# A change to a kernel

A Trainium2 kernel in raw Bass. Each change is traced through the code before it is run; then its result is given, and at the end why.

## The inputs

From the reference program:

~~~python
D_MODEL = 1024
BATCH = 1
SEQ = 256
DEPTH = 1
MEM_LEN = 256
EPS = 1e-5
NEG = -1e30
RET_HEADS = 4
RET_DK = 64
RET_DV = 128
RET_CHUNK = 128
MOBA_HEADS = 8
MOBA_HD = 64
MOBA_BLOCK = 256
MOBA_TOPK = 3
MOBA_QCHUNK = 32
MEM_HEADS = 4
MEM_HD = 128
N_BRANCH = 3
N_EXPERTS = 32
TOP_K = 4
D_FF = D_MODEL
SWIGLU_LIMIT = 7.0
SWIGLU_ALPHA = 1.702
MOE_BLOCK = 256
RET_Q = RET_HEADS * RET_DK
RET_V = RET_HEADS * RET_DV
MOBA_W = MOBA_HEADS * MOBA_HD
MEM_W = MEM_HEADS * MEM_HD
IN_SPLITS = (RET_Q, RET_Q, RET_V, RET_V, MOBA_W, MOBA_W, MOBA_W, MEM_W, N_BRANCH * D_MODEL)
D_IN = sum(IN_SPLITS)
SPLIT_POINTS = tuple(int(v) for v in np.cumsum(IN_SPLITS)[:-1])
kernel_name = "hybrid_retention_moba_memory_moe"
_drawn_inputs = setup_inputs
def setup_inputs(seed: int = 0) -> dict:
    key = jax.random.key(seed)
    ks = jax.random.split(key, 24)
    f32 = jnp.float32
    def nrm(k, shape, fan_in):
        return jax.random.normal(k, shape, f32) * (fan_in ** -0.5)
    def gain(k, shape):
        return 1.0 + 0.02 * jax.random.normal(k, shape, f32)
    L = DEPTH
    return {
        "x": jax.random.normal(ks[0], (BATCH, SEQ, D_MODEL), f32),
        "mem": jax.random.normal(ks[1], (BATCH, MEM_LEN, D_MODEL), f32),
        "g_mix": gain(ks[2], (L, D_MODEL)),
        "w_in": nrm(ks[3], (L, D_MODEL, D_IN), D_MODEL),
        "b_gate": 0.01 * jax.random.normal(ks[4], (L, N_BRANCH * D_MODEL), f32),
        "g_ret_out": gain(ks[5], (L, RET_DV)),
        "g_moba_q": gain(ks[6], (L, MOBA_HD)),
        "g_moba_k": gain(ks[7], (L, MOBA_HD)),
        "g_mem": gain(ks[8], (L, D_MODEL)),
        "w_mem_kv": nrm(ks[9], (L, D_MODEL, 2 * MEM_W), D_MODEL),
        "g_mem_q": gain(ks[10], (L, MEM_HD)),
        "g_mem_k": gain(ks[11], (L, MEM_HD)),
        "w_br_ret": nrm(ks[12], (L, RET_V, D_MODEL), RET_V),
        "w_br_moba": nrm(ks[13], (L, MOBA_W, D_MODEL), MOBA_W),
        "w_br_mem": nrm(ks[14], (L, MEM_W, D_MODEL), MEM_W),
        "w_out": nrm(ks[15], (L, D_MODEL, D_MODEL), D_MODEL),
        "g_ffn": gain(ks[16], (L, D_MODEL)),
        "w_router": nrm(ks[17], (L, D_MODEL, N_EXPERTS), D_MODEL),
        "b_router": 0.01 * jax.random.normal(ks[18], (L, N_EXPERTS), f32),
        "w_mlp1": nrm(ks[19], (L, N_EXPERTS, D_MODEL, 2 * D_FF), D_MODEL),
        "b_mlp1": 0.01 * jax.random.normal(ks[20], (L, N_EXPERTS, 2 * D_FF), f32),
        "w_mlp2": nrm(ks[21], (L, N_EXPERTS, D_FF, D_MODEL), D_FF),
        "b_mlp2": 0.01 * jax.random.normal(ks[22], (L, N_EXPERTS, D_MODEL), f32),
    }
def setup_inputs(seed=0):
    import zlib
    import numpy as np
    out = dict(_drawn_inputs(seed))
    spreads = {}
    factors = {'b_gate': 3.87,
     'g_moba_q': 11.473,
     'g_moba_k': 2.851,
     'g_mem': 4.56,
     'g_mem_q': 2.995,
     'g_mem_k': 2.812,
     'b_mlp1': 21.599,
     'b_mlp2': 24.789,
     'g_ret_out': 5.028,
     'b_router': 3.814,
     'g_ffn': 2.829}
    for name, (base, spread) in spreads.items():
        noise = np.random.default_rng([zlib.crc32(name.encode()), seed]).standard_normal(out[name].shape)
        drawn = base * np.exp(spread * noise) if base else spread * noise
        out[name] = __import__('jax').numpy.asarray(drawn.astype(out[name].dtype))
    for name, factor in factors.items():
        out[name] = (out[name] * factor).astype(out[name].dtype)
    return out
~~~

## The kernel

This version passes the check below. Parts that the changes do not touch are left out, as marked.

~~~python
import concourse.bass as bass
from concourse import mybir
from contextlib import ExitStack
F32 = mybir.dt.float32
F32R = mybir.dt.float32r
I32 = mybir.dt.int32
U32 = mybir.dt.uint32
ALU = mybir.AluOpType
ACT = mybir.ActivationFunctionType
AX = mybir.AxisListType
P = 128
S = 256
TT = S // P
D = 1024
KC = D // P
EPS = 1e-5
RET_H, RET_DK, RET_DV = 4, 64, 128
MOBA_H, MOBA_HD = 8, 64
MEM_H, MEM_HD = 4, 128
NE = 32
# ... lines 21 to 27 left out
GROUPS = [("rqk", KC), ("mq", KC), ("mk", KC), ("cq", KC), ("ck", KC), ("rv", KC), ("cv", KC), ("mv", KC), ("rg", KC)]
GROUPS += [(f"gate{i}", KC) for i in range(6)]
BRANCH_ORDER = [(n, br) for n in range(2) for br in ("moba", "ret", "mem")]
GROUPS += [(f"br_{br}{n}", 4) for n, br in BRANCH_ORDER]
GROUPS += [(f"out{n}", KC) for n in range(2)]
GI = {name: i for i, (name, _) in enumerate(GROUPS)}
W_IN_COL = {"rqk": 0, "rv": 512, "rg": 1024, "mq": 1536, "mk": 2048, "mv": 2560, "cq": 3072,
            **{f"gate{i}": 3584 + 512 * i for i in range(6)}}
UNITS = [(g, hk) for g, (_, kc) in enumerate(GROUPS) for hk in range(kc // 4)]
N_MIX = len(UNITS)
UNITS_DONE = [sum(1 for (gg, _) in UNITS if gg <= g) for g in range(len(GROUPS))]
MIX_RING = 4
NATIVE_GROUPS = ("rqk",)
PIECES = ((0, 2), (2, 4), (4, 8))
PIECE_AT = [k0 for k0, _ in PIECES]
# ... lines 43 to 58 left out
USE = {load: n // SLOTS_N for n, load in enumerate(LOADS)}
# ... lines 60 to 68 stand in the diff
        return [("split", m) for i, m in enumerate(units) if i in which]
    def tasks(*keys):
# ... lines 71 to 77 stand in the diff
               "rv": tasks(*[("qT", "ck", t) for t in tiles]),
               "cv": tasks(("ret_o", 0), ("ret_s", 2), ("ret_s", 3))}
    steps = []
# ... lines 81 to 85 left out
    for s, g in enumerate(SLOTS):
        last = g == SLOTS[-1]
        steps += splits(GI[g] + 1) + splits(GI[g] + 2) if last else splits(GI[g] + 1, (0,))
        if 0 < s <= NH // 2:
            steps += [("exp", 2 * s - 1), ("sums", 2 * s - 2), ("sums", 2 * s - 1)]
# ... lines 91 to 99 stand in the diff
        if not last:
# ... lines 101 to 105 left out
        if g == "gate5":
            steps += tasks(*[("oT", "ret", t) for t in tiles])
# ... lines 108 to 115 stand in the diff
    steps += [("split", rest.pop(0)), ("split", rest.pop(0)), ("half", "out0")]
    steps += [("group", "out1")] + tasks(*[("xT", t, 0) for t in tiles])
    steps += [("half", "out1")] + tasks(*[("xT", t, 1) for t in tiles]) + tasks(("pos",))
    assert not rest and sorted(s[1] for s in steps if s[0] == "split") == SPLIT_UNITS
    return steps
LATE = [("cnt",), ("off",), ("tabT",), ("tab",)] + [("b2", t, n) for t in range(TT) for n in range(2)]
# ... lines 122 to 125 left out
NORMS = ["x", "mem", "mq", "mk", "cq", "ck", "ret0", "ret1", "x2"]
SQUARES = [2, 2, 1, 1, 1, 1, 1, 1, 4]
SUMS = [0, 0, 1, 1, 1, 1, 1, 1, 1]
# ... lines 129 to 135 stand in the diff
N_TASKS = len(TASKS)
def host_constants():
# ... lines 138 to 141 left out
    decay = np.zeros((P, RET_H, 384))
    for h in range(RET_H):
        lg = np.log1p(-np.exp2(-5.0 - h))
# ... lines 145 to 154 stand in the diff
    misc[:, 2 * P:3 * P] = 1.0
# ... lines 156 to 161 left out
    misc[NE:2 * NE, 4 * P + 64:4 * P + 96] = np.eye(NE)
# ... lines 163 to 169 stand in the diff
        def sem(name):
            return ctx.enter_context(nc.semaphore(name))
        def sb(name, shape, dt=F32, scope=ctx):
            return scope.enter_context(nc.sbuf_tensor(name, shape, dt))
        first = ExitStack()
        rest = [sb(f"rest{i}", [P, 2048], F32R, scope=first) for i in range(MIX_RING)]
        first.close()
        raw_pair = [sb(f"raw{i}", [P, 4096]) for i in range(MIX_RING // 2)]
        raw = [raw_pair[i // 2][:, 2048 * (i % 2):2048 * (i % 2) + 2048] for i in range(MIX_RING)]
        first = ExitStack()
# ... lines 180 to 182 left out
        X = sb("X", [P, TT, D])
        first = ExitStack()
# ... lines 185 to 187 left out
        first = ExitStack()
# ... lines 189 to 191 left out
        first = ExitStack()
# ... lines 193 to 195 left out
        misc = sb("misc", [P, MISC])
        ident, before, ones, slotn = (misc[:, i * P:(i + 1) * P] for i in range(4))
# ... lines 198 to 208 left out
        fcol = gains[:, 2 * KC:3 * KC]
# ... lines 210 to 215 stand in the diff
        v8 = sb("v8", [P, TT, 8])
# ... lines 217 to 233 left out
        mix = ExitStack()
        qTs = {g: sb(f"qT_{g}", [P, 4, S], scope=mix) for g in Q_GROUPS}
# ... lines 236 to 251 stand in the diff
        retS = [PT[i][:, 0:384] for i in range(2)]
# ... lines 253 to 255 left out
        hTf = PTs[:, :].rearrange("p (k s) -> p k s", s=S)
        y = hx
# ... lines 258 to 264 stand in the diff
        sb("branch_values", [P, 2048], scope=first)
# ... lines 266 to 273 left out
        b1s = sb("b1s", [P, FF2], F32R)
        prob_pair = sb("prob_raw", [P, 4096])
        SG = sb("SG", [P, TT, SL])
# ... lines 277 to 283 stand in the diff
        Y2 = ends[:, 1280:1792]
# ... lines 285 to 287 left out
        PS = ctx.enter_context(nc.psum_tensor("PS", [P, 4096], F32))
        banks = [PS[:, i * 512:(i + 1) * 512] for i in range(8)]
        pair = [PS[:, i * 1024:(i + 1) * 1024].rearrange("p (t n) -> p t n", t=TT) for i in range(2)]
        def bank(key):
            return banks[4 + TASKS[key] % 4]
        raw_in = [sem(f"raw_in{i}") for i in range(MIX_RING)]
        ring_in = [sem(f"ring_in{i}") for i in range(SLOTS_N)]
        x_half = [sem(f"x_half{t}") for t in range(TT)]
# ... lines 296 to 302 stand in the diff
        pair_free = [sem(f"pair_free{i}") for i in range(2)]
        bank_read = [sem(f"bank_read{i}") for i in range(4)]
# ... lines 305 to 307 left out
        max_done = sem("max_done")
        exp_done = sem("exp_done")
        rcp_done = sem("rcp_done")
# ... lines 311 to 313 left out
        silu_done = sem("silu_done")
# ... lines 315 to 322 left out
        part_high = sem("part_high")
# ... lines 324 to 327 left out
        zeroed = sem("zeroed")
# ... lines 329 to 346 left out
        def mix_high_part(m):
            return mix_hi[HI_SLOT[SPLIT_UNITS.index(m)]]
        def in_sbuf(eng, key):
            n = TASKS[key]
            eng.wait_ge(bank_read[n % 4], n // 4 + 1)
# ... lines 352 to 356 left out
        def read_sem(key):
            return bank_read[TASKS[key] % 4]
        def pair_sem(g):
            return pair_free[GI[g] % 2]
# ... lines 361 to 479 left out
        def _(pool):
# ... lines 481 to 485 left out
            for i in range(6):
                if i == 2:
                    load_router(pool)
                if i >= 2:
# ... lines 490 to 502 stand in the diff
        @block.scalar
        def _(act):
            def roots(name, count, n):
                i = NORMS.index(name)
                act.wait_ge(sq_done, sum(SQUARES[:i + 1]))
                if SUMS[i]:
                    act.wait_ge(ss_done, sum(SUMS[:i + 1]))
                act.activation(stat[:, 1, 16 * i:16 * i + count], stat[:, 0, 16 * i:16 * i + count], ACT.Sqrt,
                               bias=eps, scale=1.0 / n).then_inc(sd_done, 1)
            def head_roots(name, heads, n):
                i, e = NORMS.index(name), TT * (name == "ck")
                act.wait_ge(sq_done, sum(SQUARES[:i + 1]))
                act.wait_ge(ss_done, sum(SUMS[:i + 1]))
                act.wait_ge(eps2_done, 1 + (name == "ck"))
                for t in range(TT):
                    cols = slice(16 * i + t * heads, 16 * i + (t + 1) * heads)
                    ins = act.activation(stat[:, 1, cols], stat[:, 0, cols], ACT.Sqrt, bias=eps2[:, e + t:e + t + 1], scale=1.0 / n)
                ins.then_inc(sd_done, 1)
# ... lines 521 to 530 left out
            def mix_high(m):
                k = SPLIT_UNITS.index(m)
                act.wait_ge(raw_in[m % MIX_RING], 16 * (m // MIX_RING + (m % MIX_RING >= 2)))
                if HI_LAST[k] is not None:
# ... lines 535 to 541 stand in the diff
            act.wait_ge(hTf_done, len(PIECES))
            act.activation(hTh[:, :, :], hTf, ACT.Copy).then_inc(hTh_done, 1)
            for step in STEPS:
# ... lines 545 to 561 left out
                elif step[0] == "exp":
                    h = step[1]
                    b = bank(("sc", h))
                    act.wait_ge(max_done, 2 * h + 2)
                    pr = probs[h % 4]
# ... lines 567 to 573 stand in the diff
                elif step[0] == "group":
# ... lines 575 to 584 left out
                    if g in ("mq", "mk", "cq", "ck"):
                        act.wait_ge(unit_used, UNITS_DONE[GI[g]])
                        act.wait_ge(sq_done, sum(SQUARES[:NORMS.index(g)]))
                        act.activation(sq.rearrange("p (t n) -> p t n", t=TT), P2, ACT.Square).then_inc(sq_done, 1)
                        head_roots(g, MOBA_H if g[0] == "m" else MEM_H, MOBA_HD if g[0] == "m" else MEM_HD)
                    elif g in V:
# ... lines 591 to 599 stand in the diff
                        act.activation(rgs, V["rg"][:, :, :], ACT.Sigmoid).then_inc(sig_done, 1)
# ... lines 601 to 603 left out
                else:
                    key = step[1:]
                    kind, b = key[0], bank(key)
                    if kind == "ret_o":
                        hp = key[1]
# ... lines 609 to 627 stand in the diff
                        act.activation(hTh[:, 4 * n:4 * n + 4, t * P:(t + 1) * P], b.rearrange("p (c s) -> p c s", s=P),
                                       ACT.Copy).then_inc(part_high, 1)
# ... lines 630 to 641 left out
                    elif kind == "pos":
                        act.wait_ge(rout, RI["nv"])
                        for t in range(TT):
                            act.activation(e4[:, t, :], v8[:, t, 0:4], ACT.Exp, bias=nv[:, t:t + 1],
# ... lines 646 to 657 stand in the diff
                    act.wait_ge(sq_done, sum(SQUARES[:-1]) + TT * n + t)
                    act.activation(sq[:, 0:512], X[:, t, 512 * n:512 * n + 512], ACT.Square,
                                   accum_out=stat[:, 1, 8 + TT * n + t:9 + TT * n + t]).then_inc(sq_done, 1)
# ... lines 661 to 706 left out
        def _(dve):
            def linked(ins, s, value):
                ins.then_inc(s, 1)
                dve.wait_ge(s, value)
# ... lines 711 to 749 left out
            for step in STEPS:
# ... lines 751 to 755 left out
                if step[0] == "sums":
# ... lines 757 to 769 stand in the diff
                    P2 = pair[GI[g] % 2]
                    free = pair_sem(g)
                    rx = stat[:, 2, 0:TT]
# ... lines 773 to 781 stand in the diff
                        dve.wait_ge(memT_in, 16)
# ... lines 783 to 787 left out
                    if g in ("mq", "mk", "cq", "ck"):
# ... lines 789 to 791 left out
                        dve.tensor_reduce(stat[:, 0, 16 * i:16 * i + TT * heads], sq.rearrange("p (g d) -> p g d", d=hd),
# ... lines 793 to 799 stand in the diff
                                          r.rearrange("p (g o) -> p g o", o=1).to_broadcast([P, TT * heads, hd]),
                                          ALU.mult).then_inc(free, 1)
# ... lines 802 to 845 left out
                done = read_sem(key)
                blocks = b.rearrange("p (c s) -> p c s", s=P)
                if kind == "qT":
# ... lines 849 to 860 stand in the diff
                    if h == 0:
# ... lines 862 to 866 left out
                elif kind == "ret_o":
                    hp = key[1]
                    i = NORMS.index(f"ret{hp}")
                    dve.wait_ge(sq_done, sum(SQUARES[:i + 1]))
# ... lines 871 to 877 stand in the diff
                elif kind == "sc":
                    h = key[1]
# ... lines 880 to 911 stand in the diff
                    if kind == "yT":
                        n = key[1]
                        high_part, low_part = (p[:, 4 * n:4 * n + 4, t * P:(t + 1) * P] for p in (hTh, hTl))
# ... lines 915 to 920 stand in the diff
                        dve.tensor_tensor(low_part, blocks, high_part.bitcast(F32), ALU.subtract).then_inc(done, 1)
# ... lines 922 to 1078 left out
        def _(pe):
# ... lines 1080 to 1086 left out
            for step in STEPS:
                if step[0] in ("split", "exp", "sums", "silu", "gates"):
                    continue
                if step[0] in ("group", "half", "rest"):
                    g = step[1]
                    gi_, kc = GI[g], dict(GROUPS)[g]
                    if g == "mq":
# ... lines 1094 to 1108 stand in the diff
                    if g == "out0":
                        order = {"group": [(0, 0)], "rest": [(1, 0)], "half": [(0, 1), (1, 1)]}[step[0]]
                    if g == "out1":
                        order = [(int(step[0] == "half"), hk) for hk in units]
# ... lines 1113 to 1137 stand in the diff
                            mm.then_inc(row0_done, 1)
# ... lines 1139 to 1141 left out
                key = step[1:]
# ... lines 1143 to 1153 stand in the diff
                    pe.wait_ge(pair_sem(g), GI[g] // 2 + 1)
# ... lines 1155 to 1166 stand in the diff
                    for hh in range(2):
# ... lines 1168 to 1175 left out
                elif kind == "sc":
                    br, h = HEADS[key[1]]
                    gq, gk = ("mq", "mk") if br == "moba" else ("cq", "ck")
# ... lines 1179 to 1214 stand in the diff
                    mm = transposes(lambda c: y[:, t, nn * 512 + c * P:nn * 512 + (c + 1) * P])
# ... lines 1216 to 1430 left out
    cols = [arrays[n][0].reshape(KC, P).T for n in ("g_mix", "g_mem", "g_ffn")]
# ... lines 1432 to 1444 left out
~~~

## The check

Each version is built for the chip and then run in the instruction-level simulator with its race detector on. The run must end, and the outputs must be finite and agree with the reference within bounds. A version can fail by a data race, a semaphore race, a deadlock, NaN or inf, wrong values, a read of memory that it has not written, or a refusal by the build. The simulator fills memory that was never written with NaN and refuses most reads of bytes that still belong to an earlier tile.

## Change 1, to the kernel above

~~~diff
--- before.py
+++ after.py
@@ -60,9 +60,14 @@
 LAST_DOWN = [(len(LOADS) + v) % SLOTS_N for v in range(W2U)]
 assert not set(LAST_DOWN) & {SLOT[load] for load in LOADS[-IU:]}
 Q_GROUPS = ["rqk", "mq", "mk", "cq", "ck"]
+SCORE_COLS = [slice(0, P), slice(P, 384)]
+RQK_BANKS = (0, 1, 4, 5)
 HEADS = [("moba", h) for h in range(MOBA_H)] + [("mem", h) for h in range(MEM_H)]
 NH = len(HEADS)
 SLOTS = ["mv", "rg"] + [f"gate{i}" for i in range(6)]
+def out_block(a):
+    br, h = HEADS[a]
+    return (br, h // 2) if br == "moba" else (br, h)
 def schedule():
     def splits(g, which=(0, 1)):
         units = [m for m in SPLIT_UNITS if UNITS[m][0] == g]
@@ -71,7 +76,7 @@
         return [("task",) + key for key in keys]
     tiles = range(TT)
     between = {"rqk": [],
-               "mq": tasks(*[("qT", "rqk", t) for t in tiles]),
+               "mq": [],
                "mk": tasks(*[("qT", "mq", t) for t in tiles], ("ret_s", 0), ("ret_s", 1)),
                "cq": tasks(*[("qT", "mk", t) for t in tiles]),
                "ck": tasks(*[("qT", "cq", t) for t in tiles]),
@@ -91,9 +96,7 @@
         steps += [("group", g)]
         if g == "mv":
             steps += tasks(("ret_o", 1))
-        if g == "gate4":
-            steps += tasks(*[("oT", "moba", t) for t in tiles])
-        steps += tasks(*[("pv", a) for a in (2 * s - 4, 2 * s - 3) if 0 <= a < NH])
+        steps += tasks(*[("pv",) + key for key in dict.fromkeys(out_block(a) for a in (2 * s - 4, 2 * s - 3) if 0 <= a < NH)])
         steps += tasks(*[("pT", a) for a in (2 * s - 2, 2 * s - 1) if 0 <= a < NH])
         if g == "gate4":
             steps += [("silu",)]
@@ -108,8 +111,6 @@
     rest = SPLIT_UNITS[SPLIT_3 + 2:]
     for i, (n, br) in enumerate(BRANCH_ORDER):
         steps += [("split", rest.pop(0)), ("group", f"br_{br}{n}")]
-        if i == 0:
-            steps += tasks(*[("oT", "mem", t) for t in tiles])
         if i == 4:
             steps += tasks(*[("yT", 0, t) for t in tiles])
     steps += [("group", "out0")] + tasks(*[("yT", 1, t) for t in tiles]) + [("rest", "out0")]
@@ -129,7 +130,7 @@
 ROUTE = ["lg0", "lg1", "max0", "max1", "mi0", "mi1", "if", "oh0", "oh1", "m0", "m1", "nv", "rse", "w4", "ow0", "ow1",
          "g0", "g1", "g3", "n", "off", "offr", "s1", "s2", "s3", "t1", "t2", "u1", "u2", "u3", "si", "sz",
          "posi", "gi", "bsel", "it"]
-PARTS = [s[1:] for s in schedule() if s[0] == "task" and (s[1] in ("oT", "yT"))]
+PARTS = [s[1:] for s in schedule() if s[0] == "task" and s[1] in ("pv", "oT", "yT")]
 RI = {n: i + 1 for i, n in enumerate(ROUTE)}
 STEPS = schedule()
 TASKS = {s[1:]: n for n, s in enumerate([s for s in STEPS if s[0] == "task"])}
@@ -145,10 +146,10 @@
         d = np.where(diff >= 0, np.exp(np.maximum(diff, 0) * lg), 0.0) * RET_DK ** -0.5
         decay[:, h, 0:S] = d
         decay[:, h, S:384] = d[:, 0:P]
-    alibi = np.zeros((P, TT, S))
+    alibi = np.zeros((P, 384))
     for tt in range(TT):
-        dist = (i + P * tt) - t
-        alibi[:, tt, :] = np.where(dist >= 0, -dist, -1e33)
+        dist = (i + P * tt) - t[:, 0:P * (tt + 1)]
+        alibi[:, SCORE_COLS[tt]] = np.where(dist >= 0, -dist, -1e33)
     misc = np.zeros((P, MISC))
     misc[:, 0:P] = np.eye(P)
     misc[:, P:2 * P] = (i < i.T)
@@ -163,7 +164,7 @@
     for g in range(4):
         misc[NE * g:NE * (g + 1), 4 * P + 128:4 * P + 160] = np.eye(NE)
     f = np.float32
-    return decay.reshape(P, -1).astype(f), alibi.reshape(P, -1).astype(f), misc.astype(f)
+    return decay.reshape(P, -1).astype(f), alibi.astype(f), misc.astype(f)
 def build(nc, a, out):
     ctx = ExitStack()
     with ctx:
@@ -210,6 +211,7 @@
         qgain = gains[:, 3 * KC:]
         stat = sb("stat", [P, 3, 16 * len(NORMS)])
         eps2 = sb("eps2", [P, 2 * TT])
+        rx_sq = sb("rx_sq", [P, TT])
         smx = sb("smx", [P, 4, 2 * NH])
         spare = sb("spare", [1, 4])
         lg = sb("lg", [P, TT, NE])
@@ -236,16 +238,23 @@
         bg = sb("bg", [P, 2, 512], scope=mix)
         mix.close()
         mix = ExitStack()
-        oTp = {br: [sb(f"oT_{br}{p}", [P, 4, S], F32R, scope=mix) for p in range(2)] for br in ("moba", "ret", "mem")}
+        oT_homes = {(br, p): sb(f"oT_{br}{p}", [P, 4, S], F32R, scope=mix)
+                    for br, p in (("moba", 0), ("ret", 0), ("unused", 0), ("mem", 0), ("mem", 1), ("ret", 1))}
         mem = sb("mem", [P, TT, D], scope=mix)
         V = {g: sb(f"V_{g}", [P, TT, 512], scope=mix) for g in ("rv", "cv", "mv", "rg")}
         gates = sb("gates", [P, TT, 3 * D], scope=mix)
+        first = ExitStack()
+        oT_homes["moba", 1] = sb("oT_moba1", [P, 4, S], F32R, scope=first)
+        first.close()
+        oTp = {br: [oT_homes[br, p] for p in range(2)] for br in ("moba", "ret", "mem")}
         tq = [sb(f"tq{i}", [P, TT, 512], scope=mix) for i in range(2)]
         PTs = sb("PTs", [P, 2048], scope=mix)
         hTl = sb("hTl", [P, KC, S], F32R, scope=mix)
         PT = [PTs[:, i * 512:(i + 1) * 512] for i in range(4)]
-        o = {br: sb(f"o_{br}", [P, TT, 512], scope=mix) for br in ("ret", "mem", "moba")}
-        alibi = sb("alibi", [P, TT * S], scope=mix)
+        o_ret = sb("o_ret", [P, TT, 512], scope=mix)
+        inverse = sb("inverse", [P, 4, TT, P], scope=mix)
+        b2_rows = sb("b2_rows", [P, D], scope=mix)
+        alibi = sb("alibi", [P, 384], scope=mix)
         mix.close()
         probs = [hx[:, i // 2, (i % 2) * 512:(i % 2) * 512 + 512] for i in range(4)]
         decay = gates[:, 1, 3 * D - RET_H * 384:3 * D]
@@ -258,7 +267,7 @@
         xT = hx[:, :, :].rearrange("p t (k s) -> p (t k) s", s=S)
         memT = gates[:, 0, D:3 * D].rearrange("p (k s) -> p k s", s=S)
         warm_tile = tq[1][:, 0, 0:P]
-        b2s = o["moba"][0:NE, :, :].rearrange("p t n -> p (t n)")
+        b2s = b2_rows[0:NE, :]
         b1raw = PTs[0:64, :]
         merge_pair = [sb(f"merge_raw{i}", [P, 4096]) for i in range(2)]
         first = ExitStack()
@@ -277,7 +286,7 @@
         SS = sb("SS", [P, TT, 2 * SL])
         ST = sb("ST", [P, S])
         BL = sb("BL", [P, 4, SL], F32R)
-        ends = sb("b2_and_alibi", [P, 2048 + 1536 - 128 - 3 * 256])
+        ends = sb("b2_and_alibi", [P, 2048 + 1536 - 128 - 4 * 256 + 128])
         SS2 = ends[:, 0:256].rearrange("p (t s) -> p t s", t=TT)
         STL = ends[:, 256:768]
         AT2 = ends[:, 768:1280].rearrange("p (k s) -> p k s", s=SL)
@@ -296,7 +305,8 @@
         xT_in = [sem(f"xT_in{i}") for i in range(len(PIECES))]
         first_w, second_w = [sem(f"first_w{i}") for i in range(3)], [sem(f"second_w{i}") for i in range(2)]
         memT_in = sem("memT_in")
-        hTf_done, eps2_done = sem("hTf_done"), sem("eps2_done")
+        hTf_done, eps2_done, rx_sq_done = sem("hTf_done"), sem("eps2_done"), sem("rx_sq_done")
+        inverse_done = sem("inverse_done")
         mem_in, const_in, table_in, bcast_in, b1_in, b2_in = (sem(n) for n in ("mem_in", "const_in", "table_in", "bcast_in", "b1_in", "b2_in"))
         unit_used = sem("unit_used")
         task_done = sem("task_done")
@@ -490,13 +500,11 @@
                     pool.wait_ge(pair_sem(f"gate{i - 2}"), GI[f"gate{i - 2}"] // 2 + 1)
                 pool.dma_start(bg[:, i % 2, :], a["b_gate"][0:1, 512 * i:512 * i + 512].to_broadcast([P, 512])).then_inc(bias_in[i % 2], 16)
             pool.wait_ge(pair_sem("gate5"), GI["gate5"] // 2 + 1)
-            for t in range(TT):
-                pool.wait_ge(task_done, TASKS[("oT", "moba", t)] + 1)
             pool.dma_start(b2s, a["b_mlp2"][0]).then_inc(b2_in, 16)
             pool.dma_start(bsel[:, 0:NE], a["misc"][0:64, 4 * P + 64:4 * P + 64 + NE]).then_inc(b2_in, 16)
-            pool.memset(b1s[64:P, :].bitcast(F32), 0.0).then_inc(zeroed, 1)
             pool.wait_ge(silu_done, 2)
             pool.wait_ge(y_done, 4)
+            pool.memset(b1s[64:P, :].bitcast(F32), 0.0).then_inc(zeroed, 1)
             pool.wait_ge(b1l, 1)
             pool.wait_ge(zeroed, 1)
             pool.memset(BL[:, :].bitcast(F32), 0.0).then_inc(zeroed, 1)
@@ -535,7 +543,7 @@
                     act.wait_ge(unit_used, SPLIT_UNITS[HI_LAST[k]] + 1)
                 elif k >= SPLIT_3:
                     act.wait_ge(silu_done, 2)
-                    act.wait_ge(task_done, TASKS[("pv", MOBA_H - 1)] + 1)
+                    act.wait_ge(task_done, TASKS[("pv",) + out_block(MOBA_H - 1)] + 1)
                 act.activation(mix_high_part(m)[:, :], raw[m % MIX_RING][:, :], ACT.Copy).then_inc(wh_done, 1)
             act.wait_ge(warm, 1)
             load_table(ACT.Sqrt, 1)
@@ -567,7 +575,7 @@
                     if HEADS[h][0] == "mem" and h >= 4:
                         act.wait_ge(task_done, TASKS[("pT", h - 4)] + 1)
                     for it in range(TT):
-                        cols = slice(it * S, (it + 1) * S)
+                        cols = SCORE_COLS[it] if HEADS[h][0] == "moba" else slice(it * S, (it + 1) * S)
                         act.activation(pr[:, cols], (pr if HEADS[h][0] == "moba" else b)[:, cols], ACT.Exp,
                                        bias=smx[:, 1, 2 * h + it:2 * h + it + 1],
                                        accum_out=smx[:, 2, 2 * h + it:2 * h + it + 1]).then_inc(exp_done, 1)
@@ -591,9 +599,11 @@
                         act.wait_ge(unit_used, UNITS_DONE[GI[g]])
                         norm = NORMS.index("mem" if g == "cv" else "x")
                         act.wait_ge(rs_done, norm + 1)
+                        if g == "rv":
+                            act.wait_ge(rx_sq_done, 1)
                         for t in range(TT):
-                            ins = act.activation(V[g][:, t, :], P2[:, t, :], ACT.Copy,
-                                                 scale=stat[:, 2, 16 * norm + t:16 * norm + t + 1])
+                            scale = rx_sq[:, t:t + 1] if g == "rv" else stat[:, 2, 16 * norm + t:16 * norm + t + 1]
+                            ins = act.activation(V[g][:, t, :], P2[:, t, :], ACT.Copy, scale=scale)
                         ins.then_inc(pair_sem(g), 1)
                     elif g == "gate4":
                         act.wait_ge(pair_sem("rg"), GI["rg"] // 2 + 1)
@@ -609,19 +619,23 @@
                         act.wait_ge(task_done, TASKS[key] + 1)
                         act.wait_ge(sq_done, sum(SQUARES[:NORMS.index(f"ret{hp}")]))
                         act.activation(sq[:, 0:512], b, ACT.Square).then_inc(sq_done, 1)
-                        roots(f"ret{hp}", 2 * TT, RET_DV)
+                        head_roots(f"ret{hp}", 2, RET_DV)
                     elif kind == "pT":
                         h = key[1]
                         n = 384 if HEADS[h][0] == "moba" else 512
                         act.wait_ge(task_done, TASKS[key] + 1)
                         if h >= 4:
-                            act.wait_ge(task_done, TASKS[("pv", h - 4)] + 1)
+                            act.wait_ge(task_done, TASKS[("pv",) + out_block(h - 4)] + 1)
                         act.activation(PT[h % 4][:, 0:n], b[:, 0:n], ACT.Copy).then_inc(read_sem(key), 1)
+                    elif kind == "pv":
+                        br, c = key[1:]
+                        act.wait_ge(task_done, TASKS[key] + 1)
+                        act.activation(oTp[br][0][:, c, :], b[:, 0:S], ACT.Copy).then_inc(part_high, 1)
                     elif kind == "oT":
                         br, t = key[1:]
                         act.wait_ge(task_done, TASKS[key] + 1)
                         act.activation(oTp[br][0][:, :, t * P:(t + 1) * P], b.rearrange("p (c s) -> p c s", s=P), ACT.Copy,
-                                       scale=qgain[:, 4:5] if br == "ret" else 1.0).then_inc(part_high, 1)
+                                       scale=qgain[:, 4:5]).then_inc(part_high, 1)
                     elif kind == "yT":
                         n, t = key[1:]
                         act.wait_ge(task_done, TASKS[key] + 1)
@@ -646,12 +660,13 @@
                                            accum_out=se[:, t:t + 1]).then_inc(rexp, 1)
                         load_table(ACT.Sigmoid, 3)
                 if step == ("group", "br_moba0"):
-                    act.wait_ge(task_done, TASKS[("pv", NH - 1)] + 1)
+                    act.wait_ge(task_done, TASKS[("pv",) + out_block(NH - 1)] + 1)
                     for half in range(2):
                         act.dma_start(b1raw[32 * half:32 * half + 32, :], a["b_mlp1"][0]).then_inc(b1_in, 16)
                 if step == ("group", "br_mem1"):
                     load_table(ACT.Sqrt, 1)
                     act.wait_ge(b1_in, 32)
+                    act.wait_ge(unit_used, UNITS_DONE[GI["br_moba1"]])
                     act.activation(b1s[0:64, :], b1raw, ACT.Copy).then_inc(b1h, 1)
                 for n, t in {("half", "out0"): [(0, 0), (0, 1)], ("group", "out1"): [(1, 0)], ("task", "xT", 0, 1): [(1, 1)]}.get(step, []):
                     act.wait_ge(x2_done, TT * n + t + 1)
@@ -757,13 +772,21 @@
                     h = step[1]
                     cols = slice(2 * h, 2 * h + 2)
                     dve.wait_ge(exp_done, 2 * h + 2)
-                    dve.reciprocal(smx[:, 3, cols], smx[:, 2, cols])\
-                        .then_inc(rcp_done if HEADS[h][0] == "moba" else read_sem(("sc", h)), 1)
+                    if HEADS[h][0] == "moba":
+                        linked(dve.reciprocal(smx[:, 3, cols], smx[:, 2, cols]), rcp_done, h + 1)
+                    else:
+                        dve.reciprocal(smx[:, 3, cols], smx[:, 2, cols]).then_inc(read_sem(("sc", h)), 1)
+                        in_sbuf(dve, ("sc", h))
+                    if h >= 4:
+                        dve.wait_ge(task_done, TASKS[("pT", h - 4)] + 1)
+                    for it in range(TT):
+                        ins = dve.tensor_scalar(inverse[:, h % 4, it, :], ident, smx[:, 3, 2 * h + it:2 * h + it + 1], None, ALU.mult)
+                    ins.then_inc(inverse_done, 1)
                     continue
                 if step[0] == "silu":
                     dve.wait_ge(sig_done, 1)
                     linked(dve.tensor_tensor(V["rg"][:, :, :], V["rg"][:, :, :], rgs, ALU.mult), silu_done, 1)
-                    dve.tensor_tensor(o["ret"][:, :, :], o["ret"][:, :, :], V["rg"][:, :, :], ALU.mult).then_inc(silu_done, 1)
+                    dve.tensor_tensor(o_ret[:, :, :], o_ret[:, :, :], V["rg"][:, :, :], ALU.mult).then_inc(silu_done, 1)
                     continue
                 if step[0] in ("group", "half"):
                     g = step[1]
@@ -773,9 +796,12 @@
                     if g == "rqk":
                         dve.wait_ge(const_in, 16 * N_CONST)
                         row_roots("x")
+                        dve.tensor_tensor(rx_sq[:, :], rx, rx, ALU.mult).then_inc(rx_sq_done, 1)
                         dve.wait_ge(unit_used, UNITS_DONE[GI[g]])
-                        for t in range(TT):
-                            ins = dve.tensor_scalar(tq[0][:, t, :], P2[:, t, :], rx[:, t:t + 1], None, ALU.mult)
+                        for c in (0, 2):
+                            b = RQK_BANKS[c]
+                            ins = dve.tensor_copy(qTs[g][:, c:c + 2, :],
+                                                  PS[:, 512 * b:512 * b + 1024].rearrange("p (c n) -> p c n", c=2)[:, :, 0:S])
                         ins.then_inc(free, 1)
                     if g == "mq":
                         dve.wait_ge(hTl_done, 1)
@@ -793,7 +819,7 @@
                                           AX.X, ALU.add).then_inc(ss_done, 1)
                         r = reciprocal_roots(g, TT * heads)
                         q = Q_GROUPS.index(g)
-                        if q >= 2:
+                        if q >= 3:
                             dve.wait_ge(task_done, TASKS[("qT", Q_GROUPS[q - 2], 1)] + 1)
                         dve.tensor_tensor(tq[q % 2][:, :, :].rearrange("p t (h d) -> p (t h) d", d=hd),
                                           P2.rearrange("p t (h d) -> p (t h) d", d=hd),
@@ -849,12 +875,9 @@
                     g, t = key[1:]
                     dst = qTs[g][:, :, t * P:(t + 1) * P]
                     dve.wait_ge(task_done, TASKS[key] + 1)
-                    if g == "rqk":
-                        dve.tensor_copy(dst, blocks).then_inc(done, 1)
-                    else:
-                        c = ("mq", "mk", "cq", "ck").index(g)
-                        scale = {"mq": MOBA_HD ** -0.5, "cq": MEM_HD ** -0.5}.get(g, 1.0)
-                        dve.tensor_scalar(dst, blocks, qgain[:, c:c + 1], scale, ALU.mult, ALU.mult).then_inc(done, 1)
+                    c = ("mq", "mk", "cq", "ck").index(g)
+                    scale = {"mq": MOBA_HD ** -0.5, "cq": MEM_HD ** -0.5}.get(g, 1.0)
+                    dve.tensor_scalar(dst, blocks, qgain[:, c:c + 1], scale, ALU.mult, ALU.mult).then_inc(done, 1)
                 elif kind == "ret_s":
                     h = key[1]
                     dve.wait_ge(task_done, TASKS[key] + 1)
@@ -871,7 +894,7 @@
                     dve.tensor_reduce(stat[:, 0, 16 * i:16 * i + 4], sq[:, 0:512].rearrange("p (g d) -> p g d", d=RET_DV),
                                       AX.X, ALU.add).then_inc(ss_done, 1)
                     r = reciprocal_roots(f"ret{hp}", 4)
-                    dve.tensor_tensor(o["ret"][:, :, 256 * hp:256 * hp + 256].rearrange("p t (h d) -> p t h d", d=RET_DV),
+                    dve.tensor_tensor(o_ret[:, :, 256 * hp:256 * hp + 256].rearrange("p t (h d) -> p t h d", d=RET_DV),
                                       b.rearrange("p (t h d) -> p t h d", t=TT, d=RET_DV),
                                       r.rearrange("p (t h o) -> p t h o", t=TT, o=1).to_broadcast([P, TT, 2, RET_DV]),
                                       ALU.mult).then_inc(done, 1)
@@ -880,32 +903,26 @@
                     hh, moba = HEADS[h][1], HEADS[h][0] == "moba"
                     cols = slice(2 * h, 2 * h + 2)
                     dve.wait_ge(task_done, TASKS[key] + 1)
-                    src = b
                     if moba:
                         if h >= 4:
                             dve.wait_ge(task_done, TASKS[("pT", h - 4)] + 1)
-                        src = probs[h % 4]
                         if h == 0:
                             dve.wait_ge(alibi_in, 16)
-                        dve.scalar_tensor_tensor(src, alibi[:, :], 2.0 ** (-8.0 * (hh + 1) / MOBA_H), b, ALU.mult, ALU.add)\
+                        src = probs[h % 4]
+                        dve.scalar_tensor_tensor(src[:, 0:384], alibi[:, :], 2.0 ** (-8.0 * (hh + 1) / MOBA_H), b[:, 0:384], ALU.mult, ALU.add)\
                             .then_inc(done, 1)
                         in_sbuf(dve, key)
-                    linked(dve.tensor_reduce(smx[:, 0, cols], src.rearrange("p (t s) -> p t s", s=S), AX.X, ALU.max),
-                           max_done, 2 * h + 1)
-                    dve.tensor_scalar(smx[:, 1, cols], smx[:, 0, cols], -1.0, None, ALU.mult).then_inc(max_done, 1)
+                        for it in range(TT):
+                            dve.tensor_reduce(smx[:, 1, 2 * h + it:2 * h + it + 1], src[:, SCORE_COLS[it]], AX.X, ALU.max, negate=True)\
+                                .then_inc(max_done, 1)
+                    else:
+                        linked(dve.tensor_reduce(smx[:, 0, cols], b.rearrange("p (t s) -> p t s", s=S), AX.X, ALU.max),
+                               max_done, 2 * h + 1)
+                        dve.tensor_scalar(smx[:, 1, cols], smx[:, 0, cols], -1.0, None, ALU.mult).then_inc(max_done, 1)
                 elif kind == "pv":
-                    h = key[1]
-                    br, hh = HEADS[h]
-                    hd = MOBA_HD if br == "moba" else MEM_HD
-                    dve.wait_ge(task_done, TASKS[key] + 1)
-                    if br == "moba":
-                        dve.wait_ge(rcp_done, h + 1)
-                    else:
-                        in_sbuf(dve, ("sc", h))
-                    dve.tensor_tensor(o[br][:, :, hh * hd:(hh + 1) * hd],
-                                      b[:, 0:TT * hd].rearrange("p (t d) -> p t d", d=hd),
-                                      smx[:, 3, 2 * h:2 * h + 2].rearrange("p (t o) -> p t o", o=1).to_broadcast([P, TT, hd]),
-                                      ALU.mult).then_inc(done, 1)
+                    br, c = key[1:]
+                    dve.wait_ge(part_high, PARTS.index(key) + 1)
+                    dve.tensor_tensor(oTp[br][1][:, c, :], b[:, 0:S], oTp[br][0][:, c, :].bitcast(F32), ALU.subtract).then_inc(done, 1)
                 elif kind in ("oT", "yT"):
                     t = key[2]
                     dve.wait_ge(part_high, PARTS.index(key) + 1)
@@ -915,6 +932,7 @@
                     else:
                         high_part, low_part = (p[:, :, t * P:(t + 1) * P] for p in oTp[key[1]])
                     if key[1] == "ret":
+                        dve.wait_ge(pair_sem("gate5"), GI["gate5"] // 2 + 1)
                         dve.scalar_tensor_tensor(low_part, blocks, qgain[:, 4:5], high_part.bitcast(F32), ALU.mult, ALU.subtract)\
                             .then_inc(done, 1)
                     else:
@@ -1094,15 +1112,31 @@
                         pe.wait_ge(hTl_done, 1)
                     if g == "ck":
                         pe.wait_ge(hTl_done, 2)
+                    if g == "rqk":
+                        for k in range(KC):
+                            w = raw[k // 4][:, :].rearrange("p (k n) -> p k n", k=4)[:, k % 4, :]
+                            if k in PIECE_AT:
+                                pe.wait_ge(hTf_done, PIECE_AT.index(k) + 1)
+                            if k < 3:
+                                pe.wait_ge(first_w[k], 16)
+                            if k in (4, 6):
+                                pe.wait_ge(second_w[(k - 4) // 2], 16)
+                            for c in range(4):
+                                mm = pe.matmul(banks[RQK_BANKS[c]][:, 0:S], w[:, c * P:(c + 1) * P], hTf[:, k, :],
+                                               start=(k == 0), stop=(k == KC - 1))
+                            if k % 4 == 3:
+                                mm.then_inc(unit_used, 1)
+                        unit += 2
+                        continue
                     if g.startswith("br_"):
-                        for t in range(TT):
-                            in_sbuf(pe, ("oT", g[3:-1], t))
+                        br = g[3:-1]
+                        for c in range(TT if br == "ret" else 4):
+                            in_sbuf(pe, ("oT" if br == "ret" else "pv", br, c))
                     if g == "out0":
                         for t in range(TT):
                             in_sbuf(pe, ("yT", int(step[0] == "half"), t))
                     if gi_ >= 2 and step[0] == "group":
                         pe.wait_ge(pair_free[gi_ % 2], gi_ // 2)
-                    src = hTf
                     parts = oTp[g[3:-1]] if g.startswith("br_") else (mTh, mTl) if g in ("ck", "cv") else (hTh, hTl)
                     units = list(range(kc // 4))
                     order = [(t, hk) for hk in units for t in range(TT)]
@@ -1113,25 +1147,16 @@
                     for t, hk in order:
                         m = unit + hk
                         w = raw[m % MIX_RING][:, :].rearrange("p (k n) -> p k n", k=4)
-                        if t == 0 and g not in NATIVE_GROUPS:
+                        if t == 0:
                             pe.wait_ge(wl_done, SPLIT_UNITS.index(m) + 1)
                         for kk in range(4):
                             k = 4 * hk + kk
                             rows = slice(t * P, (t + 1) * P)
-                            if t == 0 and g in NATIVE_GROUPS and k in PIECE_AT:
-                                pe.wait_ge(hTf_done, PIECE_AT.index(k) + 1)
-                            if m == 0 and t == 0 and kk < 3:
-                                pe.wait_ge(first_w[kk], 16)
-                            if m == 1 and t == 0 and kk in (0, 2):
-                                pe.wait_ge(second_w[kk // 2], 16)
-                            if g in NATIVE_GROUPS:
-                                mm = pe.matmul(pair[gi_ % 2][:, t, :], src[:, k, rows], w[:, kk, :], start=(k == 0), stop=(k == kc - 1))
-                            else:
-                                wh = mix_high_part(m)[:, :].rearrange("p (k n) -> p k n", k=4)[:, kk, :]
-                                wl = rest[m % MIX_RING][:, :].rearrange("p (k n) -> p k n", k=4)[:, kk, :]
-                                pe.matmul(pair[gi_ % 2][:, t, :], parts[0][:, k, rows], wh, start=(k == 0), stop=False)
-                                pe.matmul(pair[gi_ % 2][:, t, :], parts[0][:, k, rows], wl, start=False, stop=False)
-                                mm = pe.matmul(pair[gi_ % 2][:, t, :], parts[1][:, k, rows], wh, start=False, stop=(k == kc - 1))
+                            wh = mix_high_part(m)[:, :].rearrange("p (k n) -> p k n", k=4)[:, kk, :]
+                            wl = rest[m % MIX_RING][:, :].rearrange("p (k n) -> p k n", k=4)[:, kk, :]
+                            pe.matmul(pair[gi_ % 2][:, t, :], parts[0][:, k, rows], wh, start=(k == 0), stop=False)
+                            pe.matmul(pair[gi_ % 2][:, t, :], parts[0][:, k, rows], wl, start=False, stop=False)
+                            mm = pe.matmul(pair[gi_ % 2][:, t, :], parts[1][:, k, rows], wh, start=False, stop=(k == kc - 1))
                         if t == 1:
                             mm.then_inc(unit_used, 1)
                         elif g == "out1" and hk == units[-1]:
@@ -1143,11 +1168,12 @@
                 kind, b, n = key[0], bank(key), TASKS[key]
                 if n >= 4:
                     pe.wait_ge(bank_read[n % 4], n // 4)
-                def transposes(src, rows=P, blocks=4):
-                    for c in range(blocks):
-                        mm = pe.transpose(b[0:P, c * P:(c + 1) * P], src(c), ident)
+                def transposes(src):
+                    for c in range(4):
+                        mm = pe.transpose(b[:, c * P:(c + 1) * P], src(c), ident)
                     return mm
-                if kind == "qT" and key[1:] == ("rqk", 0):
+                if kind == "qT" and key[1:] == ("mq", 0):
+                    pe.wait_ge(pair_sem("rqk"), 1)
                     pe.wait_ge(const_in, 16 * N_CONST)
                 if kind == "qT":
                     g, t = key[1:]
@@ -1155,12 +1181,18 @@
                     mm = transposes(lambda c: tq[Q_GROUPS.index(g) % 2][:, t, c * P:(c + 1) * P])
                 elif kind == "ret_s":
                     h = key[1]
-                    po, c = 64 * (h % 2), h // 2
-                    q, k = qTs["rqk"][po:po + 64, c, :], qTs["rqk"][po:po + 64, 2 + c, :]
-                    for t in range(TT):
-                        in_sbuf(pe, ("qT", "rqk", t))
-                    pe.matmul(b[:, 0:S], k[:, 0:P], q, start=True, stop=True)
-                    mm = pe.matmul(b[:, S:384], k[:, P:S], q[:, P:S], start=True, stop=True)
+                    if h % 2:
+                        continue
+                    pe.wait_ge(pair_sem("rqk"), 1)
+                    pe.wait_ge(bank_read[(n + 1) % 4], (n + 1) // 4)
+                    heads = [(slice(64 * i, 64 * i + 64), bank(("ret_s", h + i))) for i in range(2)]
+                    q, k = qTs["rqk"][:, h // 2, :], qTs["rqk"][:, 2 + h // 2, :]
+                    for rows, sc in heads:
+                        pe.matmul(sc[:, 0:S], k[rows, 0:P], q[rows, :], start=True, stop=True)
+                    for rows, sc in heads:
+                        mm = pe.matmul(sc[:, S:384], k[rows, P:S], q[rows, P:S], start=True, stop=True)
+                    mm.then_inc(task_done, 2)
+                    continue
                 elif kind == "ret_o":
                     hp = key[1]
                     pe.wait_ge(pair_sem("rv"), GI["rv"] // 2 + 1)
@@ -1179,36 +1211,44 @@
                     for t in range(TT):
                         in_sbuf(pe, ("qT", gq, t))
                         in_sbuf(pe, ("qT", gk, t))
-                    rows, c = (slice(64 * (h % 2), 64 * (h % 2) + 64), h // 2) if br == "moba" else (slice(0, P), h)
+                    if br == "moba" and h % 2:
+                        continue
+                    if br == "moba":
+                        pe.wait_ge(bank_read[(n + 1) % 4], (n + 1) // 4)
+                        heads = [(slice(64 * i, 64 * i + 64), bank(("sc", h + i))) for i in range(2)]
+                        for it in range(TT):
+                            for rows, sc in heads:
+                                mm = pe.matmul(sc[:, SCORE_COLS[it]], qTs[gq][rows, h // 2, it * P:(it + 1) * P],
+                                               qTs[gk][rows, h // 2, 0:(it + 1) * P], start=True, stop=True)
+                        mm.then_inc(task_done, 2)
+                        continue
                     for it in range(TT):
-                        mm = pe.matmul(b[:, it * S:(it + 1) * S], qTs[gq][rows, c, it * P:(it + 1) * P], qTs[gk][rows, c, :],
+                        mm = pe.matmul(b[:, it * S:(it + 1) * S], qTs[gq][:, h, it * P:(it + 1) * P], qTs[gk][:, h, :],
                                        start=True, stop=True)
                 elif kind == "pT":
                     h = key[1]
-                    pe.wait_ge(exp_done, 2 * h + 2)
-                    order = [(0, 0), (1, 0), (1, 1)] if HEADS[h][0] == "moba" else [(0, 0), (0, 1), (1, 0), (1, 1)]
-                    mm = transposes(lambda c: probs[h % 4][:, order[c][0] * S + order[c][1] * P:order[c][0] * S + (order[c][1] + 1) * P],
-                                    blocks=len(order))
+                    pe.wait_ge(inverse_done, h + 1)
+                    order = [(0, 0), (1, P), (1, S)] if HEADS[h][0] == "moba" else [(0, 0), (1, S), (0, P), (1, S + P)]
+                    for c, (it, col) in enumerate(order):
+                        mm = pe.matmul(b[:, c * P:(c + 1) * P], probs[h % 4][:, col:col + P], inverse[:, h % 4, it, :], start=True, stop=True)
                 elif kind == "pv":
-                    h = key[1]
-                    br, hh = HEADS[h]
-                    hd, vg = (MOBA_HD, "mv") if br == "moba" else (MEM_HD, "cv")
-                    in_sbuf(pe, ("pT", h))
+                    br, c = key[1:]
+                    vg = "mv" if br == "moba" else "cv"
+                    heads = [a for a in range(NH) if out_block(a) == (br, c)]
+                    for a in heads:
+                        in_sbuf(pe, ("pT", a))
                     pe.wait_ge(pair_sem(vg), GI[vg] // 2 + 1)
-                    order = [(0, 0), (1, 0), (1, 1)] if br == "moba" else [(0, 0), (0, 1), (1, 0), (1, 1)]
-                    for c, (it, jt) in enumerate(order):
-                        last = c + 1 == len(order) or order[c + 1][0] != it
-                        mm = pe.matmul(b[:, it * hd:(it + 1) * hd], PT[h % 4][:, c * P:(c + 1) * P], V[vg][:, jt, hh * hd:(hh + 1) * hd],
-                                       start=(jt == 0), stop=last)
+                    hd = MOBA_HD if br == "moba" else MEM_HD
+                    for jt in range(TT):
+                        q0 = P * jt if br == "moba" else 0
+                        for i, a in enumerate(heads):
+                            h = HEADS[a][1]
+                            mm = pe.matmul(b[i * hd:(i + 1) * hd, q0:S], V[vg][:, jt, h * hd:(h + 1) * hd],
+                                           PT[a % 4][:, jt * S:jt * S + S - q0], start=(jt == 0), stop=(jt == 1))
                 elif kind == "oT":
                     br, t = key[1:]
-                    if br == "ret":
-                        pe.wait_ge(silu_done, 2)
-                    else:
-                        for h in range(NH):
-                            if HEADS[h][0] == br:
-                                in_sbuf(pe, ("pv", h))
-                    mm = transposes(lambda c: o[br][:, t, c * P:(c + 1) * P])
+                    pe.wait_ge(silu_done, 2)
+                    mm = transposes(lambda c: o_ret[:, t, c * P:(c + 1) * P])
                 elif kind == "yT":
                     nn, t = key[1:]
                     pe.wait_ge(y_done, 2 * nn + 2)
~~~

### Trace

1. The diff in order.
   - New tables: `SCORE_COLS`, `RQK_BANKS = (0, 1, 4, 5)`, `out_block`.
   - Schedule: `qT rqk` and `oT moba`/`oT mem` tasks go. `pv` is keyed by output block, and `PARTS` gains `pv`.
   - Host: alibi shrinks to 384 columns.
   - Buffers: `rx_sq`, `inverse` and `b2_rows` are new. The `oT` homes are reordered, `oT_moba1` shares with `tq0`, and `ends` loses 128 columns.
   - Semaphores: `rx_sq_done` and `inverse_done`.
   - Pool: two waits go and the `b1s` memset moves.
   - ACT: score columns, rv scale, `head_roots` for ret, a `pv` copy, a new wait before `b1s`.
   - DVE: `sums` builds `inverse`, rqk is a plain copy, max is negated, `pv` is a subtract.
   - PE: transposed rqk, paired `ret_s`/`sc`, `pT` as a matmul, transposed `pv`.

2. rqk on PE. For k=0..7 and c=0..3, output is `banks[RQK_BANKS[c]][:, 0:S]`, contracting 128 rows, with w columns c*128 as output partitions. Each bank holds one group, start at k=0 and stop at k=7. `first_w` is waited at k=0,1,2, `second_w` at 4 and 6, `hTf_done` at 0, 2, 4. `unit_used` rises at k=3 and 7, giving 2, and `unit += 2` agrees. DVE reads the first 256 columns of each of the four banks, in order.

3. Do tasks 0 and 1 (banks 4 and 5) overwrite rqk early? `qT mq 0` is task 0, since `between["rqk"]` and `["mq"]` are empty. It has `pe.wait_ge(pair_sem("rqk"), 1)`, raised on the second copy. That line closes it, and PE order covers task 1.

4. Missing rx scale. Scores lack rx_i·rx_j. The rv copy scales by rx_j², supplying rx_j for k and for v. The remaining rx_i cancels in the retention norm if eps becomes eps/rx_i². `head_roots(f"ret{hp}", 2, RET_DV)` takes `eps2[:, t]` with columns 16i+2t..16i+2t+2, matching the (t h) order of the sums. `mq` uses the same `eps2` on unscaled values. ACT waits `rx_sq_done` 1. The multiply reads `rx` right after `row_roots`, whose body is left out; the old next DVE instruction also read `rx`, and its `unit_used` wait came from PE work unrelated to `rx`, so it gave that read no ordering either.

5. Paired `ret_s`. Heads 0 and 1 are tasks 2 and 3: banks 6 and 7, rows 0:64 and 64:128. The second bank is guarded by `bank_read[(n + 1) % 4] >= (n + 1) // 4`. Different row tiles write different banks. The last matmul adds 2 to `task_done`, so waits for 3 and 4 pass together after both. The Trainium skill (TensorE page) says matmuls complete in program order, so one trailing increment covers all four. Heads 2 and 3 in `cv` are adjacent too.

6. Paired `sc`. it=0 writes columns 0:128, it=1 writes 128:384. A second start clears bits, not data. Adjacency of `sc` 2s and 2s+1 rests on left-out lines. DVE adds alibi over 384 columns and waits `in_sbuf`, then two reduces give −max and two increments: `max_done` is 2h+2, as ACT expects. exp uses the same `SCORE_COLS`; nothing beyond 384 is read for moba.

7. `sums`. After `exp_done` 2h+2, the reciprocal is linked on `rcp_done` h+1 (moba), or `in_sbuf(dve, ("sc", h))` waits for it (mem). Only then does `tensor_scalar` use the [P,1] pointer. This closes the same-engine hazard that the Vector page of the Trainium skill warns of. `inverse[h % 4]` is reused after `task_done` of pT h−4, issued two slots earlier: no cycle. `ident` was covered by `const_in`.

8. `pT`. out[j,i] = probs[i,j]·inverse[i]. moba blocks: columns 0 (it0), 128 (it1), 256 (it1,j1). mem order puts j0 for both it first, then j1. PE waits `inverse_done` h+1, which follows exp h.

9. `pv` (moba). At jt=0 both heads write columns 0:256 on partitions 0:64 and 64:128 from PT 0:256. At jt=1, columns 128:256 come from PT 256:384. Does the second head's start clear the first head's bits? The PSUM page puts the zero region at bank × written quadrants; quadrants 0,1 and 2,3 are separate. mem: PT 0:256 then 256:512, one group of 128 partitions. Accumulation is right.

10. Evacuation. ACT copies into the high part and raises `part_high`. DVE waits `PARTS.index(key) + 1`, subtracts, and frees the bank. The two readers of the bank are ordered. All PARTS kinds increment once, in schedule order. PE waits all four `pv` blocks before `br_moba`/`br_mem`. PT reuse: pT h waits the block of h−4, issued in the slot before.

11. Homes, in floats from the mix start. moba0 is over `qT_rqk`, ret0 `qT_mq`, unused `qT_mk`, mem0 `qT_cq`, mem1 `qT_ck`, ret1 `bg`. Moba pv begins at gate0, after `ret_s 3`: clear. Moba heads finish sc at slot 3 and mem at slot 5; mem pv is at slot 6: clear. ret1 waits `pair_sem("gate5")`, after the bias reads. moba1 over `tq[0]` is written after `qT ck` (slot rv): clear. `qT_mk` is still live at the first moba pv, and nothing is placed on it.

12. Later overlays. `b2_rows` starts at 25600+1024=26624, where `o_moba` was. Total falls 28160 to 28032, and `ends` falls 128 likewise. The `b1s` memset now follows `y_done` 4, and rows 0:64 follow `unit_used` of `br_moba1`, so moba1 is consumed if `b1s` covers it. Can that ACT wait deadlock? PE needs splits already issued by step `br_mem1`: no. The writers of `merge_raw`, which covers the permuted homes, and the place of `rgs` are left out.

13. mk writes `tq[0]` with no wait, as no earlier group uses it now. cq (q=3) waits `qT mq 1`, and ck waits `qT mk 1`. Closed.

14. Forecast. No printed line gives a certain fault. The riskiest new access is DVE writing `oT_moba1` over `tq[0]`; `part_high`, behind ACT's `task_done` wait for a `pv` issued after `qT ck`, closes it. Residual risk lies in left-out users of the moved homes. A pass is expected.

Verdict before the run: it passes the check (chance of passing: 77 in 100).

### Result

The version passed the check.

## Why change 1 passed

A near version failed with a data race:

~~~text
RaceCondition: Single-core race (core 0)
WRITE(oT_mem1) without proper synchronization with prior op READ(bg) which is DVE instruction #154, but this WRITE is only synchronized with DVE instructions through #150.
Prior Instruction I-1427 : DVE TensorScalarPtr out=[dt.float32@gates_set+5120:[[6144, 128], [1, 512]]] in=[dt.float32@PS_set+1536:[[4096, 128], [1, 512]], dt.float32@stat_set+289:[[432, 128], [1, 1]], dt.float32@bg_set:[[1024, 128], [1, 512]]] op0=AluOpType.mult reverse0=False op1=AluOpType.add reverse1=False apply_transpose=False is_tensor_scalar_addr=False is_scalar_tensor_tensor=True is_tensor_tensor_scan=False negate_second_output=False  update:S[pair_free1]++1
[cut]
~~~

From that version to this one (the hunks that bear on the fault; 2 others are left out):

~~~diff
--- before.py
+++ after.py
@@ -239,8 +239,13 @@
         mix.close()
         mix = ExitStack()
-        oTp = {br: [sb(f"oT_{br}{p}", [P, 4, S], F32R, scope=mix) for p in range(2)] for br in ("moba", "ret", "mem")}
+        oT_homes = {(br, p): sb(f"oT_{br}{p}", [P, 4, S], F32R, scope=mix)
+                    for br, p in (("moba", 0), ("ret", 0), ("unused", 0), ("mem", 0), ("mem", 1), ("ret", 1))}
         mem = sb("mem", [P, TT, D], scope=mix)
         V = {g: sb(f"V_{g}", [P, TT, 512], scope=mix) for g in ("rv", "cv", "mv", "rg")}
         gates = sb("gates", [P, TT, 3 * D], scope=mix)
+        first = ExitStack()
+        oT_homes["moba", 1] = sb("oT_moba1", [P, 4, S], F32R, scope=first)
+        first.close()
+        oTp = {br: [oT_homes[br, p] for p in range(2)] for br in ("moba", "ret", "mem")}
         tq = [sb(f"tq{i}", [P, TT, 512], scope=mix) for i in range(2)]
         PTs = sb("PTs", [P, 2048], scope=mix)
@@ -927,4 +933,5 @@
                         high_part, low_part = (p[:, :, t * P:(t + 1) * P] for p in oTp[key[1]])
                     if key[1] == "ret":
+                        dve.wait_ge(pair_sem("gate5"), GI["gate5"] // 2 + 1)
                         dve.scalar_tensor_tensor(low_part, blocks, qgain[:, 4:5], high_part.bitcast(F32), ALU.mult, ALU.subtract)\
                             .then_inc(done, 1)
~~~

The easiest place to break is reuse of `bg`. In the near version the homes stood in the order moba, ret, mem, two each. Each home is 1024 floats, so the sixth, `oT_mem1`, lay on `bg` behind the five `qT_` buffers.

The message's prior instruction writes `gates_set+5120`, which is t=1, column 2048, so gate4. It reads `bg` at offset 0 and raises `pair_free1`. Slot 6 issues `pv` for the first two memory heads right after that group. The unordered write is DVE's subtract into `oTp[br][1]`, the only printed write of that buffer, because its `part_high` wait does not cover the DVE read of `bg`.

This version puts `("mem", 1)` fifth, over `qT_ck`, and `("ret", 1)` sixth, over `bg`. The retention low part is written after `dve.wait_ge(pair_sem("gate5"), GI["gate5"] // 2 + 1)`. GI of gate5 is 14, so the wait is for 8. Its task follows group gate5, the last one to read `bg`.

The deciding rule comes from the message: even on one engine, here DVE, a write over bytes an earlier instruction reads needs a wait or an explicit drain. Change 1 also makes the Pool memset and the ACT copy into `b1s` wait longer, likely because `oT_moba1` now lies on `tq[0]`; the lines that would place `b1s` over it are not all printed.

The trace in hindsight. The forecast was right. Step 11 decided it: the recount gives the same homes, with `oT_mem1` over `qT_ck` and `oT_ret1` over `bg` behind the gate5 wait. 

Step 14 ranked `oT_moba1` over `tq[0]` as riskiest, while the near run shows the `bg` home to be the fragile one.

Steps 6 and 11 rested on left-out scheduling of `sc`. Step 4 leaned on the unseen body of `row_roots`, and step 12 left the writers of `merge_raw` and the places of `b1s` and `rgs` open. The pass settles these for the checker only; on a chip they are not run.

To carry over. When a change reorders buffers laid over dead ones, recompute which old buffer each new one covers, and require an order from the old buffer's last reader to the first write: a semaphore wait, or, when both run on the same engine, a wait or an explicit drain.
